# A change to a kernel

A Trainium2 kernel in raw Bass. Each change is traced through the code before it is run; then its result is given, and at the end why.

## The inputs

From the reference program:

~~~python
D_MODEL = 1024
BATCH = 1
SEQ = 512
DEPTH = 2
CHUNK = 64
N_MIXERS = 2
N_RWKV = (DEPTH + 1) // 2
N_MLSTM = DEPTH // 2
EPS = 1e-6
NEG = -1e30
RW_HEAD = 64
RW_HEADS = D_MODEL // RW_HEAD
LORA_W = 64
LORA_A = 64
LORA_G = 160
RW_SEGS = (D_MODEL, LORA_W, D_MODEL, D_MODEL, LORA_A, LORA_G)
RW_IN = sum(RW_SEGS)
GN_EPS = 64e-5
ML_HEADS = 8
ML_QK = D_MODEL // 2 // ML_HEADS
ML_V = D_MODEL // ML_HEADS
ML_QKW = 2 * ML_HEADS * ML_QK
ML_VW = ML_HEADS * ML_V
ML_IN = ML_QKW + 2 * ML_VW + 2 * ML_HEADS
CONV_W = 4
GATE_CAP = 15.0
D_FF = -(-(8 * D_MODEL) // (3 * 256)) * 256
N_RET_LAYERS = (DEPTH + 1) // 2
N_MLA_LAYERS = DEPTH // 2
ROPE_BASE = 10000.0
NORM_EPS = 1e-6
RET_HEADS = 4
RET_QK_DIM = D_MODEL // RET_HEADS
RET_V_DIM = 2 * RET_QK_DIM
RET_WIDTH = RET_HEADS * RET_V_DIM
RET_CHUNK = 128
MLA_HEADS = 16
MLA_NOPE = 128
MLA_ROPE = 64
MLA_V = 128
Q_LORA = 3 * D_MODEL // 4
KV_LORA = D_MODEL // 4
MLA_WIDTH = MLA_HEADS * MLA_V
Q_BLOCK = 128
PLE_DIM = 256
def setup_inputs(seed=0):
    out = dict(first_inputs(seed))
    for name, value in second_inputs(seed + 1).items():
        if name != "x":
            out[name + "_2"] = value
    return out
def setup_inputs(seed=0):
    import zlib
    import numpy as np
    out = dict(_drawn_inputs(seed))
    spreads = {}
    factors = {'rw_w2': 8.0,
     'rw_a0': 7.294,
     'rw_k_k': 6.302,
     'rw_k_a': 4.843,
     'rw_gn_w': 5.672,
     'rw_gn_b': 7.45,
     'ml_conv_b': 8.0,
     'ml_b_i': 23.401,
     'ml_hn_w': 4.421,
     'post_norm_g_2': 2.753,
     'ret_gn_g_2': 3.352,
     'mla_q_norm_g_2': 5.86,
     'mla_kv_norm_g_2': 3.603}
    for name, (base, spread) in spreads.items():
        noise = np.random.default_rng([zlib.crc32(name.encode()), seed]).standard_normal(out[name].shape)
        drawn = base * np.exp(spread * noise) if base else spread * noise
        out[name] = __import__('jax').numpy.asarray(drawn.astype(out[name].dtype))
    for name, factor in factors.items():
        out[name] = (out[name] * factor).astype(out[name].dtype)
    return out
~~~

## The kernel

This version passes the check below. Parts that the changes do not touch are left out, as marked.

~~~python
from contextlib import ExitStack
import numpy as np
import concourse.bass as bass
from concourse import mybir
F32 = mybir.dt.float32
F32R = mybir.dt.float32r
I32 = mybir.dt.int32
ALU = mybir.AluOpType
ACT = mybir.ActivationFunctionType
AX_X = mybir.AxisListType.X
P = 128
T = 512
D = 1024
KD = D // P
# ... lines 15 to 18 left out
SLOT = 2048
SLOTS = 4
# ... lines 21 to 23 left out
ML_HEADS, ML_QK, ML_V, CONV_W, GATE_CAP = 8, 64, 128, 4, 15.0
RET_HEADS, RET_QK, RET_V = 4, 256, 512
# ... lines 26 to 40 left out
    def __init__(self, sem):
        self.sem, self.n = sem, 0
# ... lines 43 to 60 left out
class Chip:
# ... lines 62 to 64 left out
        self.top = (nc.sbuf_base + 31) // 32 * 32
# ... lines 66 to 72 left out
        ring_offset = self.top
        self.ring_offset = ring_offset
# ... lines 75 to 85 left out
        self.gn_eps = self.keep("gn_eps", [P, 1])
        self.bank = [ctx.enter_context(nc.psum_tensor(f"bank{n}", [P, 512], F32)) for n in range(8)]
# ... lines 88 to 90 left out
        self.phase_done = self.sem("phase_done")
# ... lines 92 to 94 left out
        self.entries, self.phase = {}, -1
# ... lines 96 to 101 left out
    def sem(self, name):
        return self.ctx.enter_context(self.nc.semaphore(name))
    def tally(self, name):
        if name not in self.tallies:
            self.tallies[name] = Tally(self.sem(name))
        return self.tallies[name]
    def begin_phase(self):
        self.top = self.floor
# ... lines 110 to 117 left out
    def keep(self, name, shape, dt=F32):
        size = 1
        for n in shape[1:]:
            size *= n
        self.names += 1
        t = self.nc.alloc_sbuf_tensor_at(f"{name}_{self.names}", shape, dt, offset=self.top)
        self.top += (size * 4 + 31) // 32 * 32
        assert self.top <= self.limit, (name, self.top)
        return t
    def over(self, name, shape, dt, offset):
        self.names += 1
        return self.nc.alloc_sbuf_tensor_at(f"{name}_{self.names}", shape, dt, offset=offset)
# ... lines 130 to 144 left out
    def keep_warm(self, pe, n, bank=7):
# ... lines 146 to 151 left out
    def wait_pair(self, pe, u, i=0):
        pe.wait_ge(self.pair_free[u % 2], 2 * (u // 2) + 4 * i)
    def pair(self, u):
        return self.bank[2 * (u % 2)], self.bank[2 * (u % 2) + 1]
    def wait_tile(self, eng, b, j, i=0):
        eng.wait_ge(self.gemm_done, 2 * b + j + 1 + 8 * i)
    def pe_features(self, pe, b0, u0, n, kt, rhs, before=None, split=None):
# ... lines 159 to 200 left out
    def pe_tokens(self, pe, b0, u0, n, kt, lhs, before=None, split=None, between=None):
# ... lines 202 to 236 left out
    def pe_long(self, pe, b0, u0, tiles, halves, kt, rhs, before=None, split=None):
        per = 2 * halves
        step = 8 // per if per == 4 else 2
        def group(i, r):
            for tile in range(2):
                for half in range(halves):
# ... lines 243 to 251 left out
                    for k in range(kt):
# ... lines 253 to 255 left out
                        ends = kk == 0, kk == halves * kt - 1
# ... lines 257 to 272 left out
class Split:
    def __init__(self, chip, b0, n, offset=None):
        self.c, self.b0, self.prefetched, self.swapped = chip, b0, False, False
        self.high_buf = chip.w_high if offset is None else chip.over("w_high", [P, 2, SLOT], F32R, offset)
        self.rounded, self.rest = (Step(chip, name, n, chip.tally(f"{name}{chip.phase % 2}"))
                                   for name in ("w_rounded", "w_rest"))
# ... lines 279 to 293 left out
    def wait(self, pe, b, i=0):
        pe.wait_ge(self.rest.sem, self.rest.of(self.place(b)) + 4 * i)
# ... lines 296 to 298 left out
class Norm:
    def __init__(self, chip, src, dst, tiles, gain, shift=None, bank=4, rstd=None, squares=None,
# ... lines 301 to 305 left out
        self.gain, self.shift, self.bank = gain, shift, chip.bank[bank]
# ... lines 307 to 325 left out
    def root_and_round(self, act, each=None):
        if not self.rooted:
            act.wait_ge(self.mean_square[0], self.mean_square[1] + 1)
            act.activation(self.rstd[:, :], self.bank[:, :], ACT.Sqrt, bias=self.c.eps[:, :],
                           scale=1.0 / (self.tiles * P)).then_inc(self.root[0], 1)
# ... lines 331 to 353 left out
        sem = self.scaled[0] if self.shift or self.high else self.normed[0]
# ... lines 355 to 372 left out
    def wait(self, eng, k):
        eng.wait_ge(self.normed[0], self.normed[1] + k + 1)
    def wait_high(self, eng, k):
        eng.wait_ge(self.rounded[0], self.rounded[1] + k + 1)
class Step:
    def __init__(self, chip, name, results, tally=None):
        tally = tally or chip.step_tally()
        self.name, self.sem, self.base = name, tally.sem, tally.take(results)
    def of(self, k):
        return self.base + k + 1
class Load:
    def __init__(self, chip):
        tally = chip.load_tally()
        self.sem = tally.sem
        self.landed = tally.take(16) + 16
class Entry:
    def __init__(self, chip, split, b0, norm):
        self.split, self.b0, self.norm = split, b0, norm
        split.prefetched = True
        chip.entries[chip.phase] = self
class Tail:
    def __init__(self, chip, offset, u):
        self.c, self.u, self.phase = chip, u, chip.phase
        self.sq = chip.over("tail_squares", [P, 2, T], F32, offset)
        self.acc = chip.over("tail_sum", [P, T], F32, offset + 8 * T)
        self.cols = chip.over("tail_cols", [P, T // P], F32, offset + 12 * T)
        self.root_table = chip.over("root_table", [P, 1], F32, offset + 12 * T + 32)
        self.rstd = chip.bank[5]
        self.squared, self.added = Step(chip, "tail_squared", KD), Step(chip, "tail_added", KD - 2)
        self.mean, self.root, self.inverse, self.spread = (Step(chip, "tail_" + n, 1)
                                                           for n in ("mean", "root", "inverse", "spread"))
        chip.tail = self
# ... lines 405 to 467 left out
class RawEntry:
    def __init__(self, chip, split, b0, gain, high, low):
        self.split, self.b0, self.gain, self.high, self.low = split, b0, gain, high, low
        self.rounded, self.rest = (Step(chip, name, KD, chip.tally(f"{name}{chip.phase % 2}"))
                                   for name in ("entry_rounded", "entry_rest"))
        split.prefetched = True
        chip.entries[chip.phase] = self
    def parts(self, k):
        return self.high(k), self.low(k)
    def wait(self, pe, k):
        pe.wait_ge(self.rest.sem, self.rest.of(k))
    def wait_high(self, pe, k):
        pe.wait_ge(self.rounded.sem, self.rounded.of(k))
class RawTail:
    def __init__(self, chip, offset, ready, scales):
        self.c, self.ready, self.scales, self.phase = chip, ready, scales, chip.phase
        n = len(scales)
        self.acc = chip.over("tail_sums", [P, n, T], F32, offset)
        self.sq = chip.over("tail_squares", [P, n, 2, T], F32, offset + 4 * n * T)
        self.squared, self.added = Step(chip, "tail_squared", n * KD), Step(chip, "tail_added", n * (KD - 2))
        self.mean = Step(chip, "tail_mean", n)
        chip.tail = self
    def next(self):
        return self.c.entries[self.phase + 1]
    def tile_scalar(self, act, n):
        nxt, S = self.next(), len(self.scales)
        self.ready(act, n)
        act.activation(nxt.high(n), self.c.x[:, n, :], ACT.Copy, scale=nxt.gain(n)).then_inc(nxt.rounded.sem, 1)
        for i, scale in enumerate(self.scales):
            if n >= 3:
                act.wait_ge(self.added.sem, self.added.of(S * (n - 3) + i))
            act.activation(self.sq[:, i, n % 2, :] if n else self.acc[:, i, :], self.c.x[:, n, :], ACT.Square,
                           scale=scale(n)).then_inc(self.squared.sem, 1)
    def tile_vector(self, dve, n):
        nxt, S = self.next(), len(self.scales)
# ... lines 503 to 514 left out
        S = len(self.scales)
# ... lines 516 to 544 left out
KAPPA = float(np.exp(-0.5))
CHUNK = 64
NC_ = T // CHUNK
SEGS = ("r", "k", "v", "w", "a", "g")
MIX_ROW = {"r": 0, "w": 1, "k": 2, "v": 3, "a": 4, "g": 5}
class Rwkv:
    def __init__(self, chip):
        size = 4 * KD * T
        self.r_offset, self.k_offset, self.v_offset = chip.top, chip.top + size, chip.top + 2 * size
        self.cum_offset = chip.top + 3 * size
        self.nkk_offset, self.kb_offset = chip.top + 4 * size, chip.top + 5 * size
        self.all = chip.keep("rw_all", [P, 6, KD, T])
# ... lines 557 to 563 stand in the diff
    a = n // 4
    return pe.matmul(out[head_group(n), cols], chip.k("head_groups")[:, 32 * a:32 * a + 32], products,
                     start=(a == 0), stop=(a == 1))
def spread_heads(chip, pe, out, n, rows):
    g, col = head_group(n), 32 * (n % 4) + 2 * (n // 4)
    for h in range(2):
# ... lines 570 to 575 stand in the diff
    h_offset = chip.top
    hz = chip.keep("h", [P, KD, T + 1])
    xx_offset = chip.top
# ... lines 579 to 581 left out
    om = chip.keep("one_less_mix", [P, 6 * KD])
# ... lines 583 to 588 stand in the diff
    squares = lambda n: tmp[:, n % 6, :]
    product = lambda n: tmp[:, 2 + n % 4, :]
    raw = {"r": f.nkk, "k": f.kb, "w": f.nkk, "a": chip.x, "v": v_mix, "g": f.kb}
# ... lines 592 to 603 left out
    b_wa, b_g, b_l, b_v = (chip.take_blocks(n) for n in (1, 1, 1, 4))
    u_r, u_k, u_wa, u_g, u_l, u_v = (chip.take_groups(n) for n in (4, 4, 1, 1, KD, 4))
# ... lines 606 to 613 left out
    summed, scale, normed = Step(chip, "rw_summed", 8), Step(chip, "rw_scale", 4), Step(chip, "rw_normed", KD)
    part, mixed = Step(chip, "rw_part", 6 * KD), Step(chip, "rw_mixed", 6 * KD)
    x_rounded, x_rest = Step(chip, "rw_mix_rounded", 3 * KD), Step(chip, "rw_mix_rest", 3 * KD)
    first_done, low = Step(chip, "rw_first_done", 4), Step(chip, "rw_low", 2)
    lora = Step(chip, "rw_lora", KD)
# ... lines 619 to 625 stand in the diff
        if n < 4:
# ... lines 627 to 629 left out
    def tensor(pe):
# ... lines 631 to 668 left out
        def first(k, n):
# ... lines 670 to 744 left out
    def scalar(act):
# ... lines 746 to 843 left out
        for n in range(KD):
# ... lines 845 to 848 left out
            if n >= 2:
                act.wait_ge(cum.sem, cum.of(n - 2))
            act.activation(sigma(n), chip.pair(u)[0][:, :], ACT.Sigmoid,
# ... lines 852 to 866 stand in the diff
        dve.tensor_scalar(om[:, :], chip.v("mix"), -1.0, 1.0, ALU.mult, ALU.add).then_inc(one_less.sem, 1)
        dve.wait_ge(one_less.sem, one_less.of(1))
        def scale_pair(i):
# ... lines 870 to 875 left out
            dve.scalar_tensor_tensor(out=chip.mod[:, cols], in0=chip.mod[:, cols], scalar=1.0,
                                     in1=chip.v("ada_b")[:, cols], op0=ALU.add, op1=ALU.add).then_inc(scale.sem, 1)
# ... lines 878 to 926 left out
        dve.wait_ge(kk_root.sem, kk_root.of(0))
# ... lines 928 to 934 stand in the diff
        for half in range(2):
# ... lines 936 to 942 stand in the diff
                                     in1=f.k[:, n, :], op0=ALU.mult, op1=ALU.mult).then_inc(bonus.sem, 1)
        for n in range(KD):
# ... lines 945 to 950 stand in the diff
                bonus_tile(3)
                dve.wait_ge(bsum.sem, bsum.of(0))
            evicted(dve, u_l + n, 1)
            dve.tensor_scalar(product(n), f.kb[:, n, :], 1.0, chip.v("k_a")[:, n:n + 1], ALU.subtract, ALU.mult)\
               .then_inc(chain.sem, 1)
            dve.wait_ge(chain.sem, chain.of(3 * n))
            dve.scalar_tensor_tensor(out=f.kb[:, n, :], in0=f.nkk[:, n, :], scalar=-1.0, in1=f.kb[:, n, :],
                                     op0=ALU.mult, op1=ALU.mult).then_inc(chain.sem, 1)
            dve.scalar_tensor_tensor(out=f.k[:, n, :], in0=product(n), scalar=1.0, in1=f.k[:, n, :],
                                     op0=ALU.add, op1=ALU.mult).then_inc(chain.sem, 1)
# ... lines 961 to 966 stand in the diff
# ... lines 967 to 973 left out
    def sync(sp, phase):
# ... lines 975 to 979 left out
        for n in range(2):
            sp.dma_start(w_first[:, n, :], chip.io["first"][n]).then_inc(w_in[n].sem, 16)
        for i in range(4):
            chip.load(sp, b_sh + i)
            sp.dma_start(scales[i // 2][:, i % 2, :], chip.io["first"][2 + i]).then_inc(scale_in[i].sem, 16)
# ... lines 985 to 996 stand in the diff
def rwkv_chunks(chip):
    f = chip.rwkv
    nc = chip.nc
    NS = 2 * (NC_ // 2)
    half_pairs = KD // 2
    low_top = chip.top
    chip.top = chip.x_offset
    SC = [chip.keep("scores_0", [P, 2, NC_, 3 * CHUNK])]
    BK = [chip.keep("keys", [P, NC_, 2 * CHUNK])]
    assert chip.top <= chip.x_offset + KD * T * 4
    chip.top = low_top
    SC.append(chip.keep("scores_1", [P, 2, NC_, 3 * CHUNK]))
    UV = [chip.keep(f"u_v_{n}", [P, NC_, 2, CHUNK]) for n in range(2)]
    slots = [chip.ring_offset + 4 * SLOT * n for n in range(SLOTS)]
# ... lines 1011 to 1024 stand in the diff
    prod_, half = chip.keep("block_product", [64, 512]), chip.keep("block_half", [64, 8, 8])
# ... lines 1026 to 1037 stand in the diff
    level = per("level", 4)
    solved, flipped = per("solved", 18), per("flipped", 1)
# ... lines 1040 to 1046 stand in the diff
    wu_mm, u_out, w_out = per("wu_mm", 2), per("u_out", 4), per("w_out", 2)
    no_mm, n_out, o_out = per("no_mm", 2), per("n_out", 1), per("o_out", 1)
    gr_mm, g_out, r_add = per("gr_mm", 2), per("g_out", 2), per("r_add", 2)
    US = 2 * (NC_ - 1)
    gs_mm, os_mm = per("state_mm", 1, US - 2), per("state_out_mm", 1, US)
# ... lines 1052 to 1057 left out
    gate_mm, spread_mm, bonus = per("gate_mm", 1), per("bonus_spread", 1), per("bonus", 1)
# ... lines 1059 to 1074 left out
    def systems(buf, p):
        return buf[:, p, :].rearrange("p (s n) -> p s n", n=CHUNK)
    def chunk(c):
        return slice(c * CHUNK, (c + 1) * CHUNK)
# ... lines 1079 to 1085 stand in the diff
        return 7 if p == 1 else 5
    def outer_at(p):
        return {KD - 2: 4, KD - 1: 0}.get(p, 6)
# ... lines 1089 to 1096 left out
# ... lines 1097 to 1104 stand in the diff
                c = 4 * part + n
                for h in range(2):
                    mm = pe.matmul(chip.bank[first_bank(p) + 2 * part + h][:, n * P:(n + 1) * P]
                                   .rearrange("p (a t) -> p a t", a=2), keys_of(p)[rows(h), c, :], f.all[rows(h), 0:5:4, p, chunk(c)], start=True, stop=True)
                    if n == 3:
                        mm.then_inc(s_mm.sem, 1)
# ... lines 1111 to 1118 left out
        def keys(p):
# ... lines 1120 to 1206 left out
        def all_scores(n):
            keyed.wait(pe, n)
            scores(n, 0)
            scores(n, 1)
# ... lines 1211 to 1224 left out
        def second_x(q):
            x1_out.wait(pe, q)
            level.wait(pe, q, 3)
            both(0, lambda k, par, h, c: pe.matmul(
                to(k, par, h, c), systems(f.kb, q)[rows(par), system(h, c), :], X1[rows(par), system(h, c), :],
                start=True, stop=True), t2_mm)
        def second_y(q):
            t2_out.wait(pe, q)
            y1_out.wait(pe, q)
# ... lines 1234 to 1241 stand in the diff
        bk_out.wait(pe, 0)
        new_rows(1)
        r_out.wait(pe, 1)
        all_scores(2)
# ... lines 1246 to 1306 left out
        for c in range(1, NC_):
# ... lines 1308 to 1338 left out
            if c == NC_ - 2:
                gated.wait(pe, 6)
                f.sq_done.wait(pe, 3)
                for n in range(6):
# ... lines 1343 to 1358 stand in the diff
            act.activation(f.cum[:, n, :], chip.bank[gate_at(n) + 1][:, :], ACT.Copy, scale=chip.v("gn_w")[:, n:n + 1])\
               .then_inc(gate_out.sem, 1)
        def gate_bias(n):
            bonus.wait(act, n)
# ... lines 1363 to 1371 left out
        def results_out(o):
            no_mm.wait(act, o, 0)
            act.activation(systems(f.k, o), bank(new_at(o), CHUNK), ACT.Copy).then_inc(n_out.sem, 1)
            no_mm.wait(act, o, 1)
            act.activation(systems(f.nkk, o), bank(new_at(o) + 1, CHUNK), ACT.Copy).then_inc(o_out.sem, 1)
# ... lines 1377 to 1389 left out
        def rows_and_values_out(n):
# ... lines 1391 to 1400 left out
            act.activation(V[64:P, 2:NC_:2, :, :], v_[64:P, 0:3, :, :], ACT.Copy).then_inc(v_out.sem, 1)
            act.activation(V[64:P, 0, :, :], v_[64:P, 3, :, :], ACT.Copy).then_inc(v_out.sem, 1)
        def new_rows_out(n):
            r_mm.wait(act, n)
            act.activation(systems(f.k, n), bank(rows_bank(n), CHUNK), ACT.Copy).then_inc(r_out.sem, 1)
# ... lines 1406 to 1413 left out
        def flip(p):
            solved.wait(act, p)
            if p >= 2:
                inv_out[0][0].wait(act, p - 2)
# ... lines 1418 to 1434 stand in the diff
        flip(1)
        t2_out_of(0)
        new_rows_out(2)
        for p in range(2, KD):
# ... lines 1439 to 1448 left out
            if p == 2:
# ... lines 1450 to 1456 stand in the diff
# ... lines 1457 to 1483 left out
        for c in range(1, NC_):
# ... lines 1485 to 1499 left out
            if c < NC_ - 1:
                gate_copy(c + 1)
                gate_bias(c + 1)
# ... lines 1503 to 1527 stand in the diff
        product8 = prod_[:, 0:128].rearrange("p (b i j) -> p b i j", b=2, i=8)
        product = prod_[:, :].rearrange("p (i j k) -> p i j k", i=8, j=8)
        def solve_blocks(p):
            y_blocks = blocks(sub[:, p % 2, 1, :])
# ... lines 1532 to 1536 left out
            elif p == 0:
                dve.wait_ge(diagonal.sem, diagonal.of(0))
# ... lines 1539 to 1572 left out
            rows_done[0] += count
# ... lines 1574 to 1588 stand in the diff
                       .then_inc(masked.sem, 1)
        def bonus_tile(n):
            spread_mm.wait(dve, n)
            av_mm.wait(dve, n)
            dve.tensor_tensor(f.v[:, n, :], chip.bank[gate_at(n)][:, :], f.v[:, n, :], ALU.mult).then_inc(bonus.sem, 1)
# ... lines 1594 to 1606 left out
        def merge_y(q):
            if q:
                wu_mm.wait(dve, q - 1)
            merge(q, y1_mm, y1_out, Y1[:, :, :], XY[q % 2][:, 1, :, :], 1)
        def merges(q):
            merge_x(q)
            merge_y(q)
# ... lines 1614 to 1634 stand in the diff
        merges(1)
        take_rows(2)
        for p in range(3, KD):
            n, q, o = p + 1, p - 1, p - 2
# ... lines 1639 to 1645 stand in the diff
            if A:
                mask(n)
# ... lines 1648 to 1709 left out
        collect_late(NC_ - 2)
        ada_sum.wait(dve, 2 * KD - 1)
# ... lines 1712 to 1717 stand in the diff
                masked.wait(pool, 2, 0)
# ... lines 1719 to 1732 left out
        for g in range(2):
            pool.tensor_copy(f.r[:, half_pairs * g:half_pairs * (g + 1), chunk(0)],
                             f.nkk[:, half_pairs * g:half_pairs * (g + 1), chunk(0)]).then_inc(summed.sem, 1)
        y2_mm.wait(pool, KD - 1)
        for c in range(1, NC_ - 1):
            for g in range(2):
                u = 2 * c + g
                here = slice(half_pairs * g, half_pairs * (g + 1))
# ... lines 1741 to 1745 left out
    def collect(pool, u):
# ... lines 1747 to 1749 left out
        pool.tensor_tensor(r, r, f.nkk[:, half_pairs * g:half_pairs * (g + 1), chunk(c)], ALU.add)\
# ... lines 1751 to 1761 stand in the diff
                if t >= 2:
# ... lines 1763 to 1765 left out
        def send_lower(p):
            masked.wait(sp, p)
# ... lines 1768 to 1779 left out
        def send_inverse(p, which=(0, 1)):
            for n in which:
                (flipped, solved)[n].wait(sp, p)
# ... lines 1783 to 1789 stand in the diff
                                 sub[32 * par:32 * par + 32, p % 2, n, 0:256].rearrange("s (i j) -> s i j", j=16))\
                      .then_inc(inv_out[n][par].sem, 16)
        def fetch_inverse(p, n):
            if p >= 2:
                (x1_out, y1_out)[n].wait(sp, p - 2)
            for par in range(2):
                inv_out[n][par].wait(sp, p)
                sp.dma_start(XY[p % 2][rows(par), n, :, :],
                             xy_dram[par, n, :, 0:CHUNK, :].rearrange("s r t -> r s t")).then_inc(inv_in[n].sem, 16)
# ... lines 1799 to 1840 left out
    diagonal = Step(chip, "ch_diagonal", 1)
    return tensor, scalar, vector, gpsimd, sync
def rwkv_output(chip):
    chip.limit = SBUF - 8 * SLOT
# ... lines 1845 to 1960 left out
    chip.floor = chip.base_floor
# ... lines 1962 to 1973 left out
class Seven:
    A11, S1, S2, A12, S3, S4, A22 = range(7)
    QUARTER = KD // 2
    def __init__(self, chip, blocks, behind, lower, s1, s2, s4, extra, moving, banks):
        self.c, self.blocks, self.behind, self.lower = chip, blocks, behind, lower
        self.s1, self.s2, self.s4, self.extra, self.moving, self.banks = s1, s2, s4, extra, moving, banks
        n = len(blocks)
        self.done, self.seeded = Step(chip, "seven_done", 5 * n), Step(chip, "seven_seeded", 3 * n)
        self.summed, self.joined = Step(chip, "seven_summed", 4 * n), Step(chip, "seven_joined", 2 * n)
        self.rounded, self.rest = Step(chip, "seven_rounded", 7 * n), Step(chip, "seven_rest", 7 * n)
# ... lines 1984 to 2078 left out
        w_high, w_low, bank = self.high_place(d, i), self.place(d, i, 1), self.bank(d, name)
# ... lines 2080 to 2111 left out
class Forms:
    def __init__(self, chip, raw, shift, high, low, freed):
        self.c, self.raw, self.shift, self.freed = chip, raw, shift, freed
        offset = chip.top
        self.own_low = chip.keep("forms_low", [P, 3, KD // 2, HALF], F32R)
        self.own_raw = chip.over("forms", [P, 3, KD // 2, HALF], F32, offset)
        self.own_high = chip.keep("forms_high", [P, 3, KD // 2, HALF], F32R)
        self.h_high, self.h_low = high, low
        self.made, self.rounded, self.rest = (Step(chip, "forms_" + n, 4) for n in ("made", "rounded", "rest"))
# ... lines 2121 to 2185 left out
    for part in FF_UNITS:
# ... lines 2187 to 2197 left out
    first = Split(chip, b0, 2)
# ... lines 2199 to 2223 left out
    here = [chip.tally(f"ada_here{s}") for s in range(2)]
# ... lines 2225 to 2251 left out
        for p, part in enumerate(FF_UNITS):
# ... lines 2253 to 2304 left out
        for p, part in enumerate(FF_UNITS):
# ... lines 2306 to 2429 left out
        for p, part in enumerate(FF_UNITS):
# ... lines 2431 to 2559 left out
    li, bsum, ee, mm_, mt = (rows[0:H, n, :] for n in range(5))
# ... lines 2561 to 2566 left out
    here = [chip.tally(f"ada_here{s}") for s in range(2)]
# ... lines 2568 to 2575 left out
    b_v, u_v = chip.take_blocks(4), chip.take_groups(4)
# ... lines 2577 to 2586 left out
    s_mm, wt = Step(chip, "ml_s_mm", 3 * H), Step(chip, "ml_weight", 3 * H)
# ... lines 2588 to 2760 left out
        act.activation(lf, lf, ACT.Exp, scale=-GATE_CAP).then_inc(gate.sem, 1)
# ... lines 2762 to 2931 left out
        def mask(hd):
            pool.wait_ge(bc_ready.sem, bc_ready.of(hd))
            if hd >= 2:
                pool.wait_ge(ex.sem, ex.of(7 * (hd - 2) + 3))
            pool.affine_select(out=dg[:, hd % 2, :].rearrange("p (a t) -> p a t", a=ST),
                               in_=m_all[:, hd, :].rearrange("p (a t) -> p a t", a=ST), compare_op=ALU.is_ge,
                               fill=1e30, base=0, pattern=[[0, ST], [1, P]], channel_multiplier=-1)\
                .then_inc(dgm.sem, 1)
# ... lines 2940 to 3002 left out
    def __init__(self, chip, column, tables_first=False):
        self.chip, self.column = chip, column
        if not tables_first:
            self.ang, self.turns = chip.keep("angle", [P, T]), chip.keep("turns", [P, T])
        self.pos = chip.over("positions", [P, T], I32, chip.top)
        self.cos, self.sin = chip.keep("cos", [P, T]), chip.keep("sin", [P, T])
        if tables_first:
            self.ang, self.turns = chip.keep("angle", [P, T]), chip.keep("turns", [P, T])
        self.pos_ready = Load(chip)
        self.reduced = Step(chip, "rope_reduced", 8)
        self.sines = Step(chip, "rope_sines", 3)
        self.ready = Step(chip, "rope_ready", 1)
# ... lines 3015 to 3037 left out
        for q, part in enumerate((TWO_PI_1, TWO_PI_2, TWO_PI_3)):
# ... lines 3039 to 3046 left out
    def wait(self, eng):
        eng.wait_ge(self.ready.sem, self.ready.of(0))
class Post:
    def __init__(self, chip, y, split, b0, u0):
        self.y, self.split, self.b0, self.u0 = y, split, b0, u0
        chip.post, self.chip, self.phase = self, chip, chip.phase
    def next(self):
        return self.chip.entries[self.phase + 1]
def retention(chip):
    ST, RH = T // P, RET_HEADS
# ... lines 3057 to 3081 left out
    before = chip.tail
# ... lines 3083 to 3088 left out
    both, roots, inverse = Step(chip, "ret_both", 1), Step(chip, "ret_in_root", 2), Step(chip, "ret_inverse", 2)
# ... lines 3090 to 3097 left out
    s_mm, wt = Step(chip, "ret_scores", RH * ST), Step(chip, "ret_weight", RH * ST)
# ... lines 3099 to 3124 left out
        def scores(hd):
            pe.wait_ge(qk_rest.sem, qk_rest.of(4 * hd + 3))
            if hd:
                pe.wait_ge(scaled.sem, scaled.of(hd * VT - 1))
            for i in range(ST):
                out = chip.bank[4 + i][:, i * P:T]
                for a in range(2):
                    pe.matmul(out, k_high[:, a, tok(i)], q_high[:, a, i * P:T], start=(a == 0), stop=False)
                    pe.matmul(out, k_high[:, a, tok(i)], q_low[:, a, i * P:T], start=False, stop=False)
                    mm = pe.matmul(out, k_low[:, a, tok(i)], q_high[:, a, i * P:T], start=False, stop=(a == 1))
                mm.then_inc(s_mm.sem, 1)
# ... lines 3136 to 3431 left out
        chip.entries[chip.phase] = self
        split.prefetched = split.swapped = True
    def tensor(self, pe):
        chip = self.c
# ... lines 3436 to 3455 left out
        chip, a = self.c, self.a
# ... lines 3457 to 3522 left out
    def wait(self, pe, k):
        pe.wait_ge(self.rest.sem, self.rest.of(k))
# ... lines 3525 to 3531 left out
    chip.top = chip.base_floor + 4 * 6 * KD * T
# ... lines 3533 to 3542 left out
        tail, chip.out_ready = None, added
# ... lines 3544 to 3608 left out
    chip.top = chip.base_floor + 7 * 4 * KD * T
# ... lines 3610 to 3619 left out
    before = chip.tail
# ... lines 3621 to 3643 left out
    s_mm = Step(chip, "mla_scores", H * ST)
    masked, top = (Step(chip, "mla_" + n, H * ST) for n in ("masked", "max"))
# ... lines 3646 to 3657 left out
    def row(j, first=0, last=None):
# ... lines 3659 to 3665 left out
        chip.pe_features(pe, b_r, u_r, 1, KD, h_parts, split=split)
        chip.pe_features(pe, b_g, u_g, 4, KD, h_parts, split=split)
# ... lines 3668 to 3698 left out
            def scores(hd):
                a = hd % 4
                for j in range(ST):
                    if hd:
                        pe.wait_ge(ex.sem, ex.of((hd - 1) * ST + j))
                    out, keys = chip.bank[4 + j][:, 0:(j + 1) * P], slice(0, (j + 1) * P)
                    pe.matmul(out, qn_high[:, a, tok(j)], kn_high[:, a, keys], start=True, stop=False)
                    pe.matmul(out, qn_high[:, a, tok(j)], kn_low[:, a, keys], start=False, stop=False)
                    pe.matmul(out, qn_low[:, a, tok(j)], kn_high[:, a, keys], start=False, stop=False)
                    pe.matmul(out, qr[:, a, tok(j)], kr_high[:, keys], start=False, stop=False)
                    pe.matmul(out, qr[:, a, tok(j)], kr_low[:, keys], start=False, stop=True).then_inc(s_mm.sem, 1)
# ... lines 3710 to 3997 left out
        chip = Chip(nc, ctx, io)
        const_ready = chip.sem("const_ready")
        phase_done, out_done = chip.phase_done, chip.sem("out_done")
        programs, syncs = [], []
        for phase in phases:
# ... lines 4003 to 4097 left out
    both = weight_blocks(w[:, :2 * P], KD, P), weight_blocks(w[:, FF:FF + 2 * P], KD, P)
# ... lines 4099 to 4102 left out
    for part, n in zip(FF_UNITS, FF_PARTS):
# ... lines 4104 to 4197 left out
def kernel(**inputs):
# ... lines 4199 to 4215 left out
    io = {name: nc.dram_tensor(f"in_{name}", a.shape, mybir.dt.from_np(a.dtype), kind="ExternalInput").ap()
          for name, a in arrays.items()}
    io["y"] = nc.dram_tensor("out_y", (D, T), F32, kind="ExternalOutput").ap()
# ... lines 4219 to 4221 left out
~~~

## The check

Each version is built for the chip and then run in the instruction-level simulator with its race detector on. The run must end, and the outputs must be finite and agree with the reference within bounds. A version can fail by a data race, a semaphore race, a deadlock, NaN or inf, wrong values, a read of memory that it has not written, or a refusal by the build. The simulator fills memory that was never written with NaN and refuses most reads of bytes that still belong to an earlier tile.

## Change 1, to the kernel above

~~~diff
--- before.py
+++ after.py
@@ -557,7 +557,11 @@
         self.r, self.k, self.v, self.cum, self.nkk, self.kb = (self.all[:, n, :, :] for n in range(6))
         self.bsum = chip.keep("rw_bsum", [P, T])
         self.sgl = chip.keep("rw_sgl", [P, 2, T])
+        self.ends = chip.keep("chunk_decay", [P, KD, NC_])
         chip.floor = chip.top
+        self.grown, self.kept = PerPair(chip, "grown", 2, named=True), PerPair(chip, "kept", 1, named=True)
+        self.keyed, self.s_mm = PerPair(chip, "keyed", 4, named=True), PerPair(chip, "s_mm", 4, named=True)
+        self.zeros_out = PerPair(chip, "zeros_out", 64, 1, named=True)
 def head_group(n):
     return slice(32 * (n % 4), 32 * (n % 4) + 32)
 def sum_heads(chip, pe, out, n, products, cols=slice(0, T)):
@@ -570,6 +574,27 @@
         mm = pe.matmul(out[h * HEAD:(h + 1) * HEAD, :], chip.ident[g, col + h:col + h + 1].to_broadcast([32, HEAD]),
                        rows[g, :], start=True, stop=True)
     return mm
+def pair_chunks(buf, p):
+    return buf[:, p, :].rearrange("p (s n) -> p s n", n=CHUNK)
+def grow(f, act, p):
+    cum = pair_chunks(f.cum, p)
+    if p:
+        f.keyed.wait(act, p - 1)
+        f.kept.wait(act, p - 1)
+    act.activation(f.e[:, :, 1:CHUNK + 1], cum, ACT.Exp, scale=-KAPPA).then_inc(f.grown.sem, 1)
+    act.activation(f.en[:, :, :], cum, ACT.Exp, scale=KAPPA).then_inc(f.grown.sem, 1)
+    f.grown.wait(act, p, 0)
+    act.activation(f.ends[:, p, :], f.e[:, :, CHUNK], ACT.Copy).then_inc(f.kept.sem, 1)
+def key(f, dve, p, keys, keys_free):
+    f.grown.wait(dve, p)
+    a, r = pair_chunks(f.nkk, p), pair_chunks(f.r, p)
+    dve.tensor_tensor(a, a, f.e[:, :, 0:CHUNK], ALU.mult).then_inc(f.keyed.sem, 1)
+    dve.tensor_tensor(r, r, f.e[:, :, 1:CHUNK + 1], ALU.mult).then_inc(f.keyed.sem, 1)
+    keys_free()
+    two = keys[:, :, :].rearrange("p (c a) n -> p c (a n)", a=2).rearrange("p c (a n) -> p c a n", n=CHUNK)
+    for here, old in ((two[:, :, 0:4:3, :], f.kb), (two[:, :, 1:3, :], f.k)):
+        dve.tensor_tensor(here, pair_chunks(old, p).rearrange("p (c a) n -> p c a n", a=2),
+                          f.en[:, :, :].rearrange("p (c a) n -> p c a n", a=2), ALU.mult).then_inc(f.keyed.sem, 1)
 def rwkv_project(chip):
     chip.limit = SBUF
     f = chip.rwkv = Rwkv(chip)
@@ -583,6 +608,13 @@
     c_col = chip.keep("c_col", [P, KD])
     exp_table = chip.keep("exp_table", [P, 1])
     rstd_cols = chip.keep("rstd_cols", [P, T // P])
+    f.e_offset = xx_offset + 4 * KD * T
+    f.e = chip.over("decay", [P, NC_, CHUNK + 1], F32, f.e_offset)
+    f.en = chip.over("growth", [P, NC_, CHUNK], F32, f.e_offset + 4 * NC_ * (CHUNK + 1))
+    zero = chip.over("zero", [P, 260], F32, f.e_offset + 4 * NC_ * (2 * CHUNK + 1))
+    slots_2 = chip.ring_offset + 4 * SLOT * 2
+    f.first_keys = [chip.over("keys", [P, NC_, 2 * CHUNK], F32, slots_2 + n * 24 * NC_ * CHUNK) for n in range(2)]
+    f.xy_dram = chip.nc.dram_tensor("scratch_inverse", (2, 2, 8, CHUNK + 1, CHUNK), F32, kind="Internal").ap()
     h, shifted = lambda k: hz[:, k, 1:T + 1], lambda k: hz[:, k, 0:T]
     rn, sigma = tmp[:, 0, :], lambda n: tmp[:, n % 2, :]
     rstd, total = chip.bank[4][:, :], v_mix[:, 0, :]
@@ -619,7 +651,8 @@
     kk_sq, kk_sum, kk_root = Step(chip, "rw_kk_sq", KD), Step(chip, "rw_kk_sum", 2), Step(chip, "rw_kk_root", 1)
     kk_inverse, kk_spread, kk = Step(chip, "rw_kk_inverse", 2), Step(chip, "rw_kk_spread", KD), Step(chip, "rw_kk", KD)
     chain, bonus = Step(chip, "rw_key_chain", 3 * KD), Step(chip, "rw_bonus", KD)
-    cum, bsum, bcopy = Step(chip, "rw_cumsum", KD), Step(chip, "rw_bsum", 2), Step(chip, "rw_bsum_copied", 1)
+    cum, bsum = Step(chip, "rw_cumsum", KD), Step(chip, "rw_bsum", 2)
+    first, zeroed = Step(chip, "rw_first", 1), Step(chip, "rw_zeroed", 1)
     def evicted(eng, u, n):
         eng.wait_ge(chip.pair_free[u % 2], 2 * (u // 2) + n + 1)
     def r_done(eng, n):
@@ -852,15 +885,16 @@
                            bias=chip.v("w0")[:, n:n + 1]).then_inc(chip.pair_free[u % 2], 1)
             act.activation(f.kb[:, n, :], chip.pair(u)[1][:, :], ACT.Sigmoid,
                            bias=chip.v("a0")[:, n:n + 1]).then_inc(chip.pair_free[u % 2], 1)
+        act.wait_ge(cum.sem, cum.of(KD - 1))
+        grow(f, act, 0)
         for n in range(KD):
             chip.wait_tile(act, b_v + n // 2, n % 2)
             u = u_v + n // 2
             act.activation(f.v[:, n, :], chip.pair(u)[n % 2][:, :], ACT.Copy).then_inc(chip.pair_free[u % 2], 1)
             if n == 1 or n == 3:
                 split_v.high(act, b_v + 2 + n // 2)
-        act.activation(exp_table[:, :], chip.gn_eps[:, :], ACT.Exp)
-        act.wait_ge(bsum.sem, bsum.of(1))
-        act.activation(f.bsum[:, :], chip.bank[4][:, :], ACT.Copy).then_inc(bcopy.sem, 1)
+            if n == 6:
+                grow(f, act, 1)
     def vector(dve):
         dve.memset(hz[:, :, 0:1], 0.0).then_inc(one_less.sem, 1)
         dve.wait_ge(vec_in.sem, vec_in.landed)
@@ -928,7 +962,7 @@
         dve.tensor_scalar(rn, rn, 1e-12, -1.0, ALU.max, ALU.mult).then_inc(kk_inverse.sem, 1)
         dve.wait_ge(kk_inverse.sem, kk_inverse.of(0))
         dve.reciprocal(rn, rn).then_inc(kk_inverse.sem, 1)
-        def key(n):
+        def unit_key(n):
             dve.wait_ge(kk_spread.sem, kk_spread.of(n))
             dve.scalar_tensor_tensor(out=f.nkk[:, n, :], in0=f.k[:, n, :], scalar=chip.v("k_k")[:, n:n + 1],
                                      in1=chip.bank[4 + n % 4][:, :], op0=ALU.mult, op1=ALU.mult).then_inc(kk.sem, 1)
@@ -936,7 +970,7 @@
             for n in range(4 * half, 4 * half + 4):
                 rest("v", n)
             for n in range(4 * half, 4 * half + 4):
-                key(n)
+                unit_key(n)
         def bonus_tile(n):
             dve.wait_ge(chain.sem, chain.of(3 * n + 2))
             dve.scalar_tensor_tensor(out=product(n), in0=f.r[:, n, :], scalar=chip.v("r_k")[:, n:n + 1],
@@ -945,6 +979,9 @@
             evicted(dve, u_l + n, 0)
             dve.tensor_tensor_scan(f.cum[:, n, :], chip.k("chunk_keep"), sigma(n), 0.0, ALU.mult, ALU.add)\
                .then_inc(cum.sem, 1)
+        dve.wait_ge(cum.sem, cum.of(KD - 1))
+        dve.memset(f.e[:, :, 0:1], 1.0).then_inc(first.sem, 1)
+        dve.memset(zero[:, :], 0.0).then_inc(zeroed.sem, 1)
         dve.wait_ge(kk.sem, kk.of(KD - 1))
         for n in range(KD):
             if n == 4:
@@ -961,6 +998,11 @@
             if n % 4:
                 bonus_tile(n - 1)
         bonus_tile(KD - 1)
+        dve.wait_ge(first.sem, first.of(0))
+        dve.wait_ge(chain.sem, chain.of(3 * KD - 1))
+        dve.wait_ge(bonus.sem, bonus.of(KD - 1))
+        for n in range(2):
+            key(f, dve, n, f.first_keys[n], lambda: chip.wait_tile(dve, b_v + 1 + n, 1))
     def gpsimd(pool):
         for n in range(2):
             pool.wait_ge(first_rounded.sem, first_rounded.of(n))
@@ -985,12 +1027,18 @@
         sp.dma_start(chip.const[:, :], chip.io["const"]).then_inc(const_in.sem, 16)
         for b in range(b_r, chip_end):
             chip.load(sp, b)
+        sp.wait_ge(zeroed.sem, zeroed.of(0))
+        wide = f.xy_dram.rearrange("a x s r t -> (a x s r t)").rearrange("(p n) -> p n", p=P)
+        for n in range(4):
+            sp.dma_start(wide[:, n * 260:(n + 1) * 260], zero[:, :]).then_inc(f.zeros_out.sem, 16)
+    f.bsum_done = bsum
+    f.u_end = u_v + 4
     chip_end = chip.blocks
     return tensor, scalar, vector, gpsimd, sync
 class PerPair:
-    def __init__(self, chip, name, per, pairs=KD):
+    def __init__(self, chip, name, per, pairs=KD, named=False):
         self.per = per
-        self.step = Step(chip, "ch_" + name, per * pairs)
+        self.step = Step(chip, "ch_" + name, per * pairs, chip.tally("ch_" + name) if named else None)
         self.sem = self.step.sem
     def wait(self, eng, p, k=None):
         eng.wait_ge(self.sem, self.step.of(p * self.per + (self.per - 1 if k is None else k)))
@@ -1011,14 +1059,14 @@
     ada_slots = [chip.over("ada_slot", [P, 2, D], F32, slots[n]) for n in (1, 3)]
     W = chip.keep("w_rows", [P, NS, CHUNK])
     X1, Y1, Tm = (chip.keep(n, [P, NS, CHUNK]) for n in ("inv", "inv_t", "step_t"))
-    ends = chip.keep("chunk_decay", [P, KD, NC_])
+    ends = f.ends
     assert chip.top <= SBUF - 8 * SLOT
     SC.append(chip.over("scores_2", [P, 2, NC_, 3 * CHUNK], F32, slots[2]))
-    BK.append(chip.over("keys_1", [P, NC_, 2 * CHUNK], F32, slots[2]))
     UV.append(chip.over("u_v_2", [P, NC_, 2, CHUNK], F32, slots[2] + 24 * NC_ * CHUNK))
-    e, en = chip.keep("decay", [P, NC_, CHUNK + 1]), chip.keep("growth", [P, NC_, CHUNK])
     XY = [chip.keep("inverse_16", [P, 2, NS, CHUNK]),
           chip.over("inverse_16", [P, 2, NS, CHUNK], F32, slots[0])]
+    assert chip.top <= f.e_offset
+    chip.top = f.e_offset + 4 * NC_ * (2 * CHUNK + 1)
     Lm0 = chip.keep("level", [P, NS, CHUNK])
     Lm = [Lm0, chip.over("level", [P, NS, CHUNK], F32, slots[0] + 8 * NC_ * CHUNK)]
     low_t, sub = chip.keep("block_rows", [64, 272]), chip.keep("block_inverse", [64, 2, 2, 272])
@@ -1026,12 +1074,13 @@
     f.table = chip.over("gn_table", [P, 1], F32, low_top)
     f.sq = chip.over("sq", [P, KD, T], F32, chip.x_offset)
     lt_dram = nc.dram_tensor("scratch_rows", (2, 8, CHUNK + 1, CHUNK), F32, kind="Internal").ap()
-    xy_dram = nc.dram_tensor("scratch_inverse", (2, 2, 8, CHUNK + 1, CHUNK), F32, kind="Internal").ap()
+    xy_dram, zeros_out = f.xy_dram, f.zeros_out
     def per(name, n, pairs=KD):
         return PerPair(chip, name, n, pairs)
-    cleared, first = Step(chip, "ch_cleared", 2), Step(chip, "ch_first", 1)
-    grown, kept, keyed = per("grown", 2), per("kept", 1), per("keyed", 4)
-    s_mm, masked = per("s_mm", 4), per("masked", 4)
+    chip.entries[chip.phase] = f
+    cleared, bsum_copied = Step(chip, "ch_cleared", 1), Step(chip, "ch_bsum_copied", 1)
+    grown, kept, keyed, s_mm = f.grown, f.kept, f.keyed, f.s_mm
+    masked = per("masked", 4)
     bk_mm, bk_out = per("bk_mm", 2), per("bk_out", 2)
     av_mm, a_out, v_out = per("av_mm", 2), per("a_out", 1), per("v_out", 3)
     r_mm, r_out = per("r_mm", 1), per("r_out", 1)
@@ -1040,7 +1089,6 @@
     rows_out, rows_in = per("rows_out", 32), per("rows_in", 16)
     inv_out = [[per(f"inv_out_{n}_{par}", 16) for par in range(2)] for n in range(2)]
     inv_in = [per(f"inv_in_{n}", 32) for n in range(2)]
-    zeros_out = Step(chip, "ch_zeros_out", 32)
     t1_mm, t1_out, t2_mm, t2_out = per("t1_mm", 1), per("t1_out", 1), per("t2_mm", 1), per("t2_out", 1)
     x1_mm, x1_out, y1_mm, y1_out = per("x1_mm", 1), per("x1_out", 1), per("y1_mm", 1), per("y1_out", 1)
     y2_mm, y2_out = per("y2_mm", 1), per("y2_out", 1)
@@ -1079,7 +1127,7 @@
     def system(h, c):
         return 4 * h + c // 2
     def keys_of(p):
-        return BK[1 if p == 1 else 0]
+        return f.first_keys[p] if p < 2 else BK[0]
     def first_bank(p):
         return 0 if p == 1 else 4
     def rows_bank(p):
@@ -1097,8 +1145,10 @@
     def scores_of(p, par):
         return SC[p % 3][rows(par), :, par:NC_:2, :].rearrange("p h c n -> p (h c) n")
     ROWS_EARLY = 8
+    SCORES_AT = {0: (1, 0)}
     ROWS_AT = (0, 0, 0, 1, 1, 1, 1, 2)
     LOADS_AT = (0, 0, 0, 1, 1, 0, 0, 0)
+    phase = chip.phase
     def tensor(pe):
         def scores(p, part):
             for n in range(4):
@@ -1234,8 +1284,15 @@
             both(1, lambda k, par, h, c: pe.matmul(
                 to(k, par, h, c), Tm[rows(par), system(h, c), :], Y1[rows(par), system(h, c), :],
                 start=True, stop=True), y2_mm)
-        all_scores(0)
+        keyed.wait(pe, 0)
+        for part in SCORES_AT[0]:
+            if part == 0:
+                pe.wait_ge(bsum_copied.sem, bsum_copied.of(0))
+            scores(0, part)
+        chip.wait_pair(pe, f.u_end)
+        chip.wait_pair(pe, f.u_end + 1)
         all_scores(1)
+        pe.wait_ge(chip.phase_done, 4 * phase)
         turned(0)
         turned(1)
         new_rows(0)
@@ -1343,16 +1400,7 @@
                     sum_heads(chip, pe, chip.bank[6], n, f.sq[:, n, 0:T // 2], slice(0, T // 2))
         pe.sem_inc(chip.gemm_done, 2)
     def scalar(act):
-        act.wait_ge(first.sem, first.of(0))
-        def grow(p):
-            cum = systems(f.cum, p)
-            if p:
-                keyed.wait(act, p - 1)
-                kept.wait(act, p - 1)
-            act.activation(e[:, :, 1:CHUNK + 1], cum, ACT.Exp, scale=-KAPPA).then_inc(grown.sem, 1)
-            act.activation(en[:, :, :], cum, ACT.Exp, scale=KAPPA).then_inc(grown.sem, 1)
-            grown.wait(act, p, 0)
-            act.activation(ends[:, p, :], e[:, :, CHUNK], ACT.Copy).then_inc(kept.sem, 1)
+        act.activation(f.bsum[:, :], chip.bank[4][:, :], ACT.Copy).then_inc(bsum_copied.sem, 1)
         def gate_copy(n):
             gate_mm.wait(act, n)
             wu_mm.wait(act, n)
@@ -1418,17 +1466,15 @@
                 inv_out[0][1].wait(act, p - 2)
             act.activation(square(sub[:, p % 2, 0, :]), square(sub[:, p % 2, 1, :]).rearrange("p m j -> p j m"), ACT.Copy)\
                .then_inc(flipped.sem, 1)
-        grow(0)
-        grow(1)
         keys_out(0)
         rows_and_values_out(0)
-        grow(2)
+        grow(f, act, 2)
         keys_out(1)
         rows_and_values_out(1)
         new_rows_out(0)
         new_rows_out(1)
         flip(0)
-        grow(3)
+        grow(f, act, 3)
         keys_out(2)
         rows_and_values_out(2)
         t1_out_of(0)
@@ -1450,7 +1496,7 @@
                 t1_out_of(q)
             if A:
                 if n + 1 < KD:
-                    grow(n + 1)
+                    grow(f, act, n + 1)
                 if p > 2:
                     flip(p)
                 keys_out(n)
@@ -1503,25 +1549,12 @@
             if c == 2:
                 o_high(1)
     def vector(dve):
-        dve.memset(e[:, :, 0:1], 1.0).then_inc(first.sem, 1)
-        dve.memset(XY[0][:, :, :, :], 0.0).then_inc(cleared.sem, 1)
-        dve.memset(sub[:, :, :, :], 0.0).then_inc(cleared.sem, 1)
-        dve.wait_ge(cleared.sem, cleared.of(1))
-        dve.memset(sub[:, :, 1, 0:256:17], 1.0).then_inc(diagonal.sem, 1)
-        dve.wait_ge(first.sem, first.of(0))
-        def key(p):
-            grown.wait(dve, p)
-            a, r = systems(f.nkk, p), systems(f.r, p)
-            dve.tensor_tensor(a, a, e[:, :, 0:CHUNK], ALU.mult).then_inc(keyed.sem, 1)
-            dve.tensor_tensor(r, r, e[:, :, 1:CHUNK + 1], ALU.mult).then_inc(keyed.sem, 1)
-            if p >= 2:
-                bk_mm.wait(dve, p - 1 if p > 2 else 0)
-            two = keys_of(p)[:, :, :].rearrange("p (c a) n -> p c (a n)", a=2).rearrange("p c (a n) -> p c a n", n=CHUNK)
-            pairs_of = lambda ap: ap.rearrange("p (c a) n -> p c a n", a=2)
-            dve.tensor_tensor(two[:, :, 0:4:3, :], pairs_of(systems(f.kb, p)), pairs_of(en[:, :, :]), ALU.mult)\
-               .then_inc(keyed.sem, 1)
-            dve.tensor_tensor(two[:, :, 1:3, :], pairs_of(systems(f.k, p)), pairs_of(en[:, :, :]), ALU.mult)\
-               .then_inc(keyed.sem, 1)
+        def next_key(p):
+            key(f, dve, p, keys_of(p), lambda: bk_mm.wait(dve, p - 1) if p > 2 else None)
+        def clear():
+            dve.memset(sub[:, :, :, :], 0.0).then_inc(cleared.sem, 1)
+            dve.wait_ge(cleared.sem, cleared.of(0))
+            dve.memset(sub[:, :, 1, 0:256:17], 1.0).then_inc(diagonal.sem, 1)
         def blocks(ap):
             return ap.rearrange("p (b x) -> p b x", b=2)[:, :, 0:128].rearrange("p b (i j) -> p b i j", j=16)[:, :, 0:8, 0:8]
         low_blocks, low_all = blocks(low_t), square(low_t)
@@ -1574,15 +1607,15 @@
         def merge(q, mm, out, dst, old, at_):
             mm.wait(dve, q)
             dve.tensor_tensor(dst, bank(at_, CHUNK), old, ALU.add).then_inc(out.sem, 1)
-        def mask(n, only=None):
+        def mask(n):
             if n >= 3:
                 gr_mm.wait(dve, n - 3)
                 no_mm.wait(dve, n - 3)
             if n == 2:
                 bk_mm.wait(dve, 1)
-            for part in range(2) if only is None else (only,):
+            for m, part in enumerate(SCORES_AT.get(n, (0, 1))):
                 for h in range(2):
-                    s_mm.wait(dve, n, 2 * part + h)
+                    s_mm.wait(dve, n, 2 * m + h)
                     dve.tensor_tensor(SC[n % 3][:, h, 4 * part:4 * part + 4, CHUNK:3 * CHUNK],
                                       bank(first_bank(n) + 2 * part + h, P),
                                       chip.k("causal").unsqueeze(1).to_broadcast([P, 4, P]), ALU.mult)\
@@ -1614,21 +1647,20 @@
         def last_merge(o):
             y1_out.wait(dve, o)
             merge(o, y2_mm, y2_out, Y1[:, :, :], Y1[:, :, :], 1)
-        key(0)
-        key(1)
         mask(0)
+        clear()
         mask(1)
         take_rows(2)
         solve_blocks(0)
         solve_corner(0)
-        key(2)
+        next_key(2)
         mask(2)
         solve_blocks(1)
         solve_corner(1)
         merges(0)
         last_merge(0)
         solve_blocks(2)
-        key(3)
+        next_key(3)
         add_reads(0)
         mask(3)
         solve_corner(2)
@@ -1639,7 +1671,7 @@
             A = n < KD
             last_merge(o)
             if A:
-                key(n)
+                next_key(n)
             solve_blocks(p)
             start_corner(p)
             finish_corner(p)
@@ -1712,6 +1744,7 @@
         ada_finish(chip, dve, 3 * KD, 5 * KD, ada_biased, ada_one_plus)
         collect_late(NC_ - 1)
     def gpsimd(pool):
+        zeros_out.wait(pool, 0)
         for p in range(KD):
             masked.wait(pool, p)
             if p == 1:
@@ -1751,11 +1784,6 @@
             .then_inc(summed.sem, 1)
     def sync(sp, phase):
         sp.wait_ge(chip.phase_done, 4 * phase)
-        sp.wait_ge(cleared.sem, cleared.of(0))
-        wide = xy_dram.rearrange("a x s r t -> (a x s r t)").rearrange("(p n) -> p n", p=P)
-        zero = XY[0][:, :, :, :].rearrange("p x s n -> p (x s n)")
-        for n in range(2):
-            sp.dma_start(wide[:, n * 520:(n + 1) * 520], zero[:, 0:520]).then_inc(zeros_out.sem, 16)
         loads_sent = [0]
         def send_rows(count):
             for t in range(loads_sent[0], loads_sent[0] + count):
@@ -1783,7 +1811,7 @@
                 if p:
                     inv_in[n].wait(sp, p - 1)
                 elif n == 0:
-                    sp.wait_ge(zeros_out.sem, zeros_out.of(31))
+                    zeros_out.wait(sp, 0)
                 for par in range(2):
                     sp.dma_start(xy_dram[par, n].rearrange("s r t -> (s r t)").rearrange("(b x) -> b x", x=1040)[:, 0:1024]
                                  .rearrange("b (i t) -> b i t", t=CHUNK)[:, :, 0:16],
~~~

### Trace

1. The hunks, in order.
 - `Rwkv` keeps `ends` (256 bytes per partition) and makes named counters `grown`, `kept`, `keyed`, `s_mm`, `zeros_out`.
 - `grow` and `key` become module functions.
 - The project phase overlays `f.e`, `f.en` and `zero` at `xx_offset + 4*KD*T`, puts `first_keys` in ring slots 2 and 3, and creates `xy_dram`.
 - `bcopy` goes; `first` and `zeroed` come.
 - Project ACT runs `grow` 0 and 1 and loses the wait on `bsum` with the copy of bank 4.
 - Project DVE gets two memsets and two `key` calls. SP sends four zero DMAs. `f.bsum_done` and `f.u_end` are stored.
 - Chunks: `BK[1]` goes, `chip.top` jumps past `f.en`, `chip.entries[chip.phase] = f` is added, and `SCORES_AT` reorders pair 0.
 - PE waits on `bsum_copied`, two pairs, then `phase_done`. ACT starts with the bank 4 copy. DVE clears `sub` after `mask(0)`. Pool and SP wait on `zeros_out`.

2. Zero source sizes. `xy_dram` holds 2·2·8·65·64 = 133120 floats, or 1040 per partition row. Four DMAs of 260 columns cover it. Each adds 16, giving 64; `PerPair(..., 64, 1)` waits for base + 64, the full total. SP waits on `zeroed` before reading. The Trainium skill's DMA page says only the full count shows that all data landed, and that count is used.

3. Overlay of `zero`. `f.e` takes 8·65·4 = 2080 bytes and `f.en` 2048, so `zero` starts at +4128 and takes 1040. Chunks sets `chip.top` to the same +4128, so `zero` lies inside `Lm0` (2048 bytes). `sub` starts later and is not touched. Pool's first line `zeros_out.wait(pool, 0)` orders its later work behind the DMA reads. The lines that first write `Lm0` are left out.

4. Do the early keys hit live weights? `slots_2` is slot 2; a slot is 8192 bytes. Keys 0 take +0 to +4096 (slot 2) and keys 1 take +12288 to +16384 (slot 3). `key(n)` first calls `wait_tile(dve, b_v + 1 + n, 1)`. `first` supplies two weight blocks and four scale blocks by separate DMAs. With four `b_sh`, two remaining `r`, four `k` and one each of `wa`, `g`, `l`, `b_v` would be 13, so blocks 14 and 15 would sit in slots 2 and 3 and block 16 in slot 0. The exact allocation lines are left out; this count agrees with the waits.

5. Chunk aliases of those keys. `SC[2]` covers +0 to +12288, and `mask(2)` waits `bk_mm` of pair 1, after PE's scores and turns of pairs 0 and 1. `UV[2]` covers +12288 to +16384, and ACT writes it after `keys_out(2)`, later still in PE's order. `BK[0]` is first written at `next_key(2)`, behind `mask(0)` and `mask(1)`; `next_key(3)` waits `bk_mm` 2.

6. Decay counters. Project ACT waits `cum.of(7)`, then writes `e[:, :, 1:65]` and `en`. DVE writes column 0 and waits `first`. `key(0)` waits `grown` entry 1, all `chain` and all `bonus`. At n = 6 ACT's `grow(1)` waits `keyed` 0 and `kept` 0. Could this lock? `key(0)` needs tile 1 of `b_v + 1`, which ACT has already evicted as n = 3; no later ACT work is needed. `key(1)` then needs `grown` of pair 1 and tile 1 of `b_v + 2`, evicted as n = 5. No cycle. In chunks, `grow(2)` waits `keyed` 1. The occupant of `e_offset` before is on left-out lines.

7. Scores order. For pair 0, PE issues part 1 first: banks 6 and 7, `s_mm` entries 0 and 1. Part 0 then uses banks 4 and 5, entries 2 and 3. `mask(0)` enumerates (1, 0) and waits `2*m + h`, with m = 0 for part 1. Entries and banks agree. For pair 1, parts 0 and 1 use banks 0 to 3, preceded by `wait_pair` on `u_end` and `u_end + 1`, which demand all project evictions of both pairs.

8. `clear()` memsets `sub`, waits `cleared.of(0)`, then writes the diagonal. Its count shrank from 2 to 1 and the printed SP wait on it is removed. `mask(0)` comes first and follows PE's project matmuls through `s_mm`, so `sub` may replace their memory.

9. Bank 4. Before, the reader was:
 `act.wait_ge(bsum.sem, bsum.of(1))`
 `act.activation(f.bsum[:, :], chip.bank[4][:, :], ACT.Copy)`
 Now the copy is the first line of chunks' `scalar`, with no wait before it. The producer is `sum_heads`' second half, whose last input is `product(7)` from `bonus_tile(KD - 1)`, one of DVE's last project operations. ACT's project tail is the v evictions and `grow(1)`, which waits `keyed` 0.

10. Does `grow(1)` close step 9 indirectly? `keyed` 0 shows that DVE finished all bonus products, since `key(0)` follows `dve.wait_ge(bonus.sem, bonus.of(KD - 1))`. It shows nothing of PE's second-half matmuls that consume them. The v tile waits show only that PE reached those tiles, and the order of v against `bsum` on PE is on left-out lines. `f.bsum_done = bsum` is stored for this dependency, yet no printed line reads it. DVE's `bsum.of(0)` covers the first half only.

11. Does a phase barrier close it? The driver lines are left out. `chip.entries[chip.phase] = f` and the late `pe.wait_ge(chip.phase_done, 4 * phase)` show that PE passes the boundary early. Old DVE code began with unguarded memsets over project memory, which suggests a barrier for the other engines. Whether PE's contribution marks completion of its matmuls is not printed. The Trainium skill's PSUM page warns that a sequencer increment may fire while a matmul is in flight, and that a completion wait must hang on the matmul itself or on a drain.

12. The reverse direction is guarded: PE's part 0 waits `bsum_copied`. A forward race would be PE writing bank 4 while ACT reads it.

13. Weighing. Zeroing, keys, pair counters and scores order hold on the printed lines. The one open access is ACT's read of bank 4 after the second `bsum` matmul, whose wait was removed and whose stored step is unused. A completing barrier in the driver could still save it. The forecast is an unordered PE write and ACT read on bank 4, with a pass as the serious alternative.

Verdict before the run: it fails with a data race (chance of passing: 42 in 100).

### Result

The version passed the check. It also gave the right result on a Trainium2 chip.

## Why change 1 passed

A near version failed with a data race:

~~~text
PsumBankConflict: PSUM bank conflict (core 0): DVE READ(bank4) and the earlier Activation READ(bank4) both use PSUM bank 4, partitions 0-31, and nothing orders them: the earlier instruction is Activation instruction #164 and engine DVE is only synchronized with Activation instructions through #163.
Prior Instruction I-16435 : ACT Activation wait:S[phase_done]>=4 out=[dt.float32@rw_bsum_16_64_set:[[512, 128], [1, 512]]] in=[dt.float32@bank4_set:[[512, 128], [1, 512]], 0, 1, 0] func=ActivationFunctionType.Copy  update:S[step2]++1
[cut]
~~~

From that version to this one:

~~~diff
--- before.py
+++ after.py
@@ -1146,4 +1146,5 @@
         return SC[p % 3][rows(par), :, par:NC_:2, :].rearrange("p h c n -> p (h c) n")
     ROWS_EARLY = 8
+    SCORES_AT = {0: (1, 0)}
     ROWS_AT = (0, 0, 0, 1, 1, 1, 1, 2)
     LOADS_AT = (0, 0, 0, 1, 1, 0, 0, 0)
@@ -1285,7 +1286,8 @@
                 start=True, stop=True), y2_mm)
         keyed.wait(pe, 0)
-        scores(0, 1)
-        pe.wait_ge(bsum_copied.sem, bsum_copied.of(0))
-        scores(0, 0)
+        for part in SCORES_AT[0]:
+            if part == 0:
+                pe.wait_ge(bsum_copied.sem, bsum_copied.of(0))
+            scores(0, part)
         chip.wait_pair(pe, f.u_end)
         chip.wait_pair(pe, f.u_end + 1)
@@ -1606,5 +1608,5 @@
             mm.wait(dve, q)
             dve.tensor_tensor(dst, bank(at_, CHUNK), old, ALU.add).then_inc(out.sem, 1)
-        def mask(n, only=None):
+        def mask(n):
             if n >= 3:
                 gr_mm.wait(dve, n - 3)
@@ -1612,7 +1614,7 @@
             if n == 2:
                 bk_mm.wait(dve, 1)
-            for part in range(2) if only is None else (only,):
+            for m, part in enumerate(SCORES_AT.get(n, (0, 1))):
                 for h in range(2):
-                    s_mm.wait(dve, n, 2 * part + h)
+                    s_mm.wait(dve, n, 2 * m + h)
                     dve.tensor_tensor(SC[n % 3][:, h, 4 * part:4 * part + 4, CHUNK:3 * CHUNK],
                                       bank(first_bank(n) + 2 * part + h, P),
~~~

The place where the near version broke is pair 0's reversed score order. `scores(0, 1)` runs first, into banks 6 and 7, and takes `s_mm` entries 0 and 1. `scores(0, 0)` follows PE's wait on `bsum_copied`, fills banks 4 and 5, and takes entries 2 and 3. `mask(0)` now enumerates `(1, 0)` and waits `s_mm.wait(dve, n, 2 * m + h)`. So its read of bank 4 needs entry 2, which PE can increment only after ACT's copy of bank 4.

The near version had the same PE order but waited `2 * part + h`. For part 0, h = 0 that is entry 0, raised by the bank 6 matmul. DVE could read bank 4 with nothing ordering that read after ACT's copy, which is the named pair: `rw_bsum` is written by Activation #164 and DVE is synchronized only through #163. The deciding rule comes from the code (counter index against issue order). The message and the PSUM page add that two engines' reads of one bank and quadrant conflict too.

ACT's copy itself carries `wait:S[phase_done]>=4` in the message, so a phase barrier stands before it. That each contribution to it marks completion is not printed; the race detector's pass makes it likely. The chip run gave the right result.

The trace in hindsight. The forecast was wrong. Steps 9 and 13 went wrong: step 9 took `act.activation(f.bsum[:, :], chip.bank[4][:, :], ACT.Copy)` to have "no wait before it", and step 13 let that decide. Step 10 is right that `grow(1)` does not order the copy after the matmuls. The message shows that this instruction waits on `phase_done`. Printed code pointed there: the old chunks phase had `dve.memset(XY[0][:, :, :, :], 0.0)` among DVE's opening memsets without a local wait, `sync` opens with `sp.wait_ge(chip.phase_done, 4 * phase)`, and PE's own wait was placed explicitly after its early scores. Step 11 noted the first and the last of these clues and rightly left the barrier open; step 13 then ranked the race above it, on an `f.bsum_done` that it called unused although the driver lines are left out, and on an increment that might not mark completion.

Step 7 did trace the real risk correctly, entries and banks alike. Step 4 has a slip: `key` does not first call `wait_tile`; it multiplies `a` and `r`, then calls `keys_free()` before writing the keys. The keys are still guarded. Its block count of 13 rests partly on assumed allocations. The trace named no second fault.

To carry over. When a change reorders the parts that raise a shared counter, recompute which entry each reader waits for, since an index by part no longer names the issue position. When a wait is dropped as work moves across a phase boundary, weigh the barrier that the old phase's unguarded first writes already relied on.
